# A change to a kernel

A Trainium2 kernel in raw Bass. Each change is traced through the code before it is run; then its result is given, and at the end why.

## The inputs

From the reference program:

~~~python
D_MODEL = 1024
BATCH = 1
SEQ = 256
DEPTH = 2
M_HEADS = 4
M_HEAD_DIM = 64
M_WIDTH = M_HEADS * M_HEAD_DIM
A_HEADS = 8
A_HEAD_DIM = 64
A_WIDTH = A_HEADS * A_HEAD_DIM
S_GROUPS = 16
S_GROUP_DIM = 16
S_WIDTH = S_GROUPS * S_GROUP_DIM
S_STATE = 64
D_MIX = M_WIDTH + A_WIDTH + S_WIDTH
CONV_K = 4
M_CHUNK = 64
MOBA_BLOCK = 256
MOBA_TOPK = 3
MOBA_QCHUNK = 32
ROPE_THETA = 500000.0
ROPE_DIM = A_HEAD_DIM // 4
N_GROUPS = 4
EXPERTS_PER_GROUP = 8
N_EXPERTS = N_GROUPS * EXPERTS_PER_GROUP
EXPERT_TOPK = 2
D_EXPERT = 512
DISPATCH_BLOCK = 128
EPS = 1e-6
COL_SIZES = [M_WIDTH, M_WIDTH, M_WIDTH, M_WIDTH, M_HEADS, M_HEADS,
             A_WIDTH, A_WIDTH, A_WIDTH,
             S_WIDTH]
D_IN = int(sum(COL_SIZES))
COL_SPLITS = [int(c) for c in np.cumsum(COL_SIZES)[:-1]]
kernel_name = "hymba_style_mlstm_moba_s5_hmoe"
F32 = jnp.float32
~~~

The reference program's inputs, by name, type and shape:

~~~text
x: float32 [1, 256, 1024]
norm1_g: float32 [2, 1024]
w_in: float32 [2, 1024, 2824]
m_bias_i: float32 [2, 4]
m_bias_f: float32 [2, 4]
m_conv_w: float32 [2, 4, 512]
m_conv_b: float32 [2, 512]
m_out_g: float32 [2, 4, 64]
a_q_g: float32 [2, 64]
a_k_g: float32 [2, 64]
a_out_g: float32 [2, 8, 64]
s_a_re: float32 [2, 16, 64]
s_a_im: float32 [2, 16, 64]
s_b_re: float32 [2, 16, 64, 16]
s_b_im: float32 [2, 16, 64, 16]
s_c_re: float32 [2, 16, 16, 64]
s_c_im: float32 [2, 16, 16, 64]
s_d: float32 [2, 16, 16]
s_log_dt: float32 [2, 16]
s_glu_w: float32 [2, 256, 256]
s_glu_b: float32 [2, 256]
s_out_g: float32 [2, 16, 16]
w_out: float32 [2, 1024, 1024]
norm2_g: float32 [2, 1024]
r_group_w: float32 [2, 1024, 4]
r_group_b: float32 [2, 4]
r_expert_w: float32 [2, 1024, 32]
r_expert_b: float32 [2, 32]
e_w_gate: float32 [2, 32, 1024, 512]
e_w_up: float32 [2, 32, 1024, 512]
e_w_down: float32 [2, 32, 512, 1024]
~~~

## The kernel

This version passes the check below. Parts that the changes do not touch are left out, as marked.

~~~python
import math
from contextlib import ExitStack
from functools import partial
import numpy as np
import concourse.bass as bass
from concourse import mybir
L = 2
T = 256
D = 1024
P = 128
NT = T // P
KD = D // P
DIN = 2824
MH, AH, HD = 4, 8, 64
SG, SH, SS = 16, 16, 64
ST = SG * SS // P
NE, DE = 32, 512
KF = DE // P
UT = 32
PAIR = 2 * UT
NPAIR = NE // 2
MAXN = 32
Q = 4
NCH = T // Q
NQ = NCH + Q
NTILE = 11
TILE = 4096
GAP = 8
EPS = 1e-6
NEG = -1e30
MASKED = -2.0 ** 100
LARGE = 2.0 ** 63
TURN = 6.283185
ROUND = 12582912.0
GRID = 3072.0
# ... lines 36 to 39 left out
ALU = mybir.AluOpType
ACT = mybir.ActivationFunctionType
X = mybir.AxisListType.X
C_IDENT = 0
C_MQK = 128
C_BEFORE = 256
C_ONES = 384
C_BLK = 512
C_CMASK = 640
C_T = 768
C_TT = C_T + PAIR + 1
C_COS = C_TT + NQ
C_SIN = C_COS + NT * 8
C_GID = C_SIN + NT * 8
C_P = C_GID + NE
C_EPS = C_P + 1
C_MHALF = C_EPS + 1
NC = C_MHALF + 2
C_SEL = NC
R_CW, R_CB, R_MG, R_AG, R_SG, R_SD, R_GB, R_LR, R_LI, R_DT = 0, 16, 20, 22, 26, 28, 30, 32, 40, 48
NR = 56
def halves(a):
    bits = np.ascontiguousarray(a.astype(np.float32)).view(np.uint32)
    assert not (bits & 0xffff).any()
    return (bits[:, 0::2] >> 16 | bits[:, 1::2]).astype(np.uint32).view(np.float32)
def constants():
    c = np.zeros((P, NC + MH * P), np.float32)
# ... lines 67 to 82 left out
    for h in range(MH):
        c[h, C_SEL + P * h:C_SEL + P * h + P] = 1
    c[:, C_GID:C_GID + NE] = np.arange(NE) // 8
    c[:, C_P] = p
    c[:, C_EPS] = EPS
    c[:, C_MHALF:C_MHALF + 2] = -0.5
    return c
def build(nc, out, consts, x, norm1_g, w_in, m_bias_i, m_bias_f, m_conv_w, m_conv_b, m_out_g, a_q_g, a_k_g, a_out_g,
          s_a_re, s_a_im, s_b_re, s_b_im, s_c_re, s_c_im, s_d, s_log_dt, s_glu_w, s_glu_b, s_out_g, w_out, norm2_g,
          r_group_w, r_group_b, r_expert_w, r_expert_b, e_w_gate, e_w_up, e_w_down):
    with ExitStack() as ctx:
        def sb(name, shape, dt=F32):
            return ctx.enter_context(nc.sbuf_tensor(name, shape, dt))
        def sem(name):
            return ctx.enter_context(nc.semaphore(name))
        flat = sb("ring", [P, NTILE * TILE + GAP + 2 * T])
        def tile(t, o=0, n=TILE):
            a = TILE * t + (GAP if t == NTILE - 1 else 0) + o
            return flat[:, a:a + n]
        def over(t, o, shape):
            n = math.prod(shape)
            names = " ".join(f"x{i}" for i in range(len(shape)))
            sizes = {f"x{i}": n for i, n in enumerate(shape)}
            return tile(t, o, n).rearrange(f"p ({names}) -> p {names}", **sizes)
        cst = sb("cst", [P, NC])
        xres = sb("xres", [P, NT, D])
        xs = over(7, 0, (NT, D))
        hT = sb("hT", [P, KD, T])
        late = NTILE * TILE + GAP
        mixT = flat[:, late - 6 * T:late + 2 * T].rearrange("p (k t) -> p k t", k=KD)
        small = sb("small", [P, 330])
# ... lines 114 to 145 left out
        probT = over(0, 1024, (2, 512))
        vm = flat[:, TILE * (NTILE - 1):TILE * (NTILE - 1) + NT * MH * (HD + 1)]
        v65 = vm[:, :].rearrange("p (j h d) -> p j h d", j=NT, h=MH)
        so = over(10, 512, (NT, T))
# ... lines 150 to 152 left out
        bT = mixT[:, :, :].rearrange("p k t -> p (k t)").rearrange("p (r i n) -> p r i n", r=2, i=ST)
        ctl = sb("ctl", [1, 2 + 2 * NPAIR], I32)
        past = sb("past", [1, 2])
        idx = sb("idx", [P, 2, NT, 8], U32)
# ... lines 157 to 162 left out
        gr = [xs[0:MH, i // 3, T + T * (i % 3):2 * T + T * (i % 3)] for i in range(6)]
        work = hT[:, :, :].rearrange("p k t -> p (k t)")
        xTe = work[:, 0:512].rearrange("p (k s) -> p k s", k=KD)
        Y = work[:, 512:1024]
        hTe = work[:, 1024:1280].rearrange("p (c s) -> p c s", c=2)
        hitT = work[:, 1280:1536].rearrange("p (j t) -> p j t", j=NT)
        es = work[:, 1536:1792]
        hx = work[:, 1792:2048]
        hit = scr[:, 0:128].rearrange("p (j s) -> p j s", j=NT)
        hitw = scr[:, 128:384].rearrange("p (j h s) -> p j h s", j=NT, h=2)
        rows_g = mixT[:, 6:8, :].rearrange("p k t -> p (k t)")
        hit2 = scr[:, 384:640].rearrange("p (a j s) -> p a j s", a=2, j=NT)
        hit3 = scr[:, 640:896].rearrange("p (a j s) -> p a j s", a=2, j=NT)
        rt = so[:, :, :].rearrange("p j n -> p (j n)")
        rv = vm[:, 0:512]
        PS = ctx.enter_context(nc.psum_tensor("PS", [P, 8, 512], F32))
        ident = cst[:, C_IDENT:C_IDENT + P]
        ones = cst[:, C_ONES:C_ONES + P]
        eps = cst[:, C_EPS:C_EPS + 1]
        s_cst = sem("constants_in")
        s_x = sem("x_in")
        s_gain = sem("gains_in")
        s_par = [sem(f"{k}_in") for k in ("rows", "s5_and_head_weights", "router_weights", "glu_weights_and_selectors")]
        NPAR = (10, 8, 4, 2)
        s_win = [sem(f"w_in_{c}") for c in range(6)]
        s_wo = sem("w_out_in")
        s_tile = [sem(f"expert_tile_in_{t}") for t in range(NTILE)]
        s_pj = sem("projected")
        s_xad = sem("residual_added")
        s_xca = sem("residual_copied_by_scalar")
        s_xcv = sem("residual_copied_by_vector")
        s_half = [sem(f"last_down_half_in_{u}") for u in range(2)]
        s_rs = sem("row_scales")
        s_dg = sem("row_scales_diagonal")
        s_rsp = sem("row_scales_spread")
        s_rsb = sem("row_scales_by_feature")
        s_xT = sem("xs_turned")
        s_hTv = sem("hT_by_vector")
        s_hTa = sem("hT_by_scalar")
        s_dr = sem("log_steps_spread")
        s_pcp = sem("columns_turned")
        s_pc = sem("columns_ready")
        s_cm = sem("C_masked")
        s_cTp = sem("C_turned")
        s_cT = sem("CT_ready")
        s_bb = sem("B_discrete")
        s_bTp = sem("B_turned")
        s_bT = sem("BT_ready")
        s_dt = sem("steps_exponent")
        s_lr = sem("decay_exponents")
        s_mag = sem("decays_ready")
        s_frac = sem("phases_ready")
        s_zr = sem("mixer_buffers_cleared")
        s_u4 = sem("u_by_steps_in")
        s_cA = sem("C_with_powers")
        s_tp = sem("taps_product")
        s_tap = sem("taps_ready")
        s_td = sem("taps_applied")
        s_tab = sem("tables_ready")
        s_uT = sem("uT_ready")
        s_cv = sem("conv_filled")
        s_cy = sem("conv_done")
        s_ce = sem("conv_log")
# ... lines 226 to 252 left out
        s_qT = sem("qkT_ready")
# ... lines 254 to 305 left out
        s_dd = sem("pair_down_product")
        s_used = (s_gd, s_ud, s_dd)
        s_hw = sem("pair_weighted_hits")
        s_eg = sem("pair_gate_exp")
# ... lines 310 to 316 left out
        def sc(o, n=ST):
            return small[:, o:o + n]
        ss, rs, nrs = sc(0, 2), sc(2, 2), sc(4, 2)
        phih, phil, dtc, fr, fi, den, t0, t1 = (sc(16 + 8 * i) for i in range(8))
# ... lines 321 to 348 left out
        mk = rt[:, 256:384].rearrange("p (a j n) -> p a j n", a=2, j=NT)
        mks = rt[:, 384:448].rearrange("p (j n) -> p j n", j=NT)
        rnk = rv[:, 0:64].rearrange("p (j n) -> p j n", j=NT)
        cnt = rv[:, 64:96]
        nu = rv[:, 96:128].rearrange("p (i u) -> p i u", u=2)
        npass = rv[:, 128:144]
        pend = rv[:, 144:160]
        pst = rv[:, 160:192].rearrange("p (i u) -> p i u", u=2)
        fr32 = rv[:, 192:256].rearrange("p (j n) -> p j n", j=NT)
        rtm = rv[:, 256:384].rearrange("p (a j n) -> p a j n", a=2, j=NT)
        upr = rt[0:1, 160:176]
        C_NP, C_PASS = 1, 1 + NPAIR
        c_tot, c_p0 = ctl[0:1, 0:1], ctl[0:1, C_PASS:C_PASS + 1]
        x_v = x.rearrange("b (j p) d -> p (b j) d", p=P)
        out_v = out.rearrange("b (j p) d -> p (b j) d", p=P)
        win_v = w_in.rearrange("l (p k) n -> l p k n", k=KD)
        wo_v = w_out.rearrange("l (k p) n -> l p k n", p=P)
        we_v = [w.rearrange("l e (p k) f -> (l e) p (k f)", p=P) for w in (e_w_gate, e_w_up, e_w_down)]
        CH = [[(2568, 256), (1024, 8)], [(1032, 512)], [(1544, 512)], [(2056, 512)], [(0, 512)], [(512, 512)]]
        def wchunk(c):
            w = sum(n for _, n in CH[c])
            t = (8, 9, 0, 1, 2, 3)[c]
            return tile(t, 0, KD * w).rearrange("p (k n) -> p k n", k=KD)
        wout = flat[:, 8 * TILE:10 * TILE].rearrange("p (k n) -> p k n", k=KD)
        NLOAD = 3 * NE
        def expert_of(n):
            return 2 * (n // 6) + n % 2
        def kind_of(n):
            return n % 6 // 2
        def arrivals(l, n):
            t = n % NTILE
            return t, 16 * (l * len(range(t, NLOAD, NTILE)) + n // NTILE + 1)
        def at(ap, l):
            return ap[bass.ds(l, 1)]
        block = ctx.enter_context(nc.Block())
        def wait_apart(eng, s, value):
            if isinstance(value, int):
                eng.wait_ge(s, value)
                return
            value = eng.to_reg(value)
            eng.wait_ge(s_cst, 16)
            eng.wait_ge(s, value)
        QK_BANK = (6, 7, 6, 7)
        OUT_BANK = (2, 7, 3, 5)
        def unit(u):
            if u < 2:
                return 0, P, range(u, AH, 2)
            h0 = (0, 4, 1, 5)[u - 2]
            return 1, T, range(h0, h0 + 3, 2)
        def xads(n, j):
            return 4 * (n // 2) + 2 * j + 2
        def wait_rows(eng, n, j):
            if n == 0:
                eng.wait_ge(s_x, 16)
            elif n % 2:
                eng.wait_ge(s_xad, xads(n, j))
            else:
                eng.wait_ge((s_xca, s_xcv)[j], n)
        def load_small(eng, l, groups=(0, 1, 2)):
            n = [0, 0, 0, 0]
            def par(dst, src, g=0):
                n[g] += 1
                if g in groups:
                    eng.dma_start(dst, src).then_inc(s_par[g], 16)
            def row(r, src, k):
                par(rows[r:r + k, :], src)
            row(R_LR, at(s_a_re, l).rearrange("l (i a) s -> (l i) (a s)", a=2), ST)
            row(R_LI, at(s_a_im, l).rearrange("l (i a) s -> (l i) (a s)", a=2), ST)
            par(ldt[:, 0:2], at(s_log_dt, l).rearrange("l (i a) -> (l i) a", a=2))
            row(R_CW, at(m_conv_w, l).rearrange("l j (c p) -> (l j c) p", p=P), 16)
            row(R_CB, at(m_conv_b, l).rearrange("l (c p) -> (l c) p", p=P), 4)
            row(R_MG, at(m_out_g, l).rearrange("l (c h) d -> (l c) (h d)", h=2), 2)
            row(R_AG, at(a_out_g, l).rearrange("l (c h) d -> (l c) (h d)", h=2), 4)
            row(R_SG, at(s_out_g, l).rearrange("l (c h) d -> (l c) (h d)", h=8), 2)
            row(R_SD, at(s_d, l).rearrange("l (c h) d -> (l c) (h d)", h=8), 2)
            row(R_GB, at(s_glu_b, l).rearrange("l (c p) -> (l c) p", p=P), 2)
            par(bi[:, 0:1], at(m_bias_i, l).rearrange("l h -> h l"), 1)
            par(bi[:, 1:2], at(m_bias_f, l).rearrange("l h -> h l"), 1)
            for r, (b, c) in enumerate(((s_b_re, s_c_re), (s_b_im, s_c_im))):
                par(cmat[:, r], at(c, l).rearrange("l (c g) h s -> (l g h) c s", c=2), 1)
                par(bmat[:, r], at(b, l).rearrange("l (i a) s h -> (l a s) i h", a=2), 1)
            par(qkg[:, 0, :], at(a_q_g, l).broadcast_to([P, HD]), 1)
            par(qkg[:, 1, :], at(a_k_g, l).broadcast_to([P, HD]), 1)
            par(gluw[:, :, :], at(s_glu_w, l).rearrange("l (c p) n -> (l p) c n", p=P), 3)
            par(sel[0:MH, :, :].rearrange("p h n -> p (h n)"), consts[0:MH, C_SEL:C_SEL + MH * P], 3)
            par(rw[:, :, 0:4], at(r_group_w, l).rearrange("l (p k) n -> (l p) k n", k=KD), 2)
            par(rw[:, :, 4:36], at(r_expert_w, l).rearrange("l (p k) n -> (l p) k n", k=KD), 2)
            par(rb[:, 0:4], at(r_group_b, l).broadcast_to([P, 4]), 2)
            par(rb[:, 4:36], at(r_expert_b, l).broadcast_to([P, NE]), 2)
            assert tuple(n) == NPAR, n
        def parameters(eng, g, l):
            eng.wait_ge(s_par[g], 16 * NPAR[g] * (l + 1))
        @block.sync
        def _(sp):
            def load_matrix(l, n):
                t = n % NTILE
                sp.dma_start(tile(t), we_v[kind_of(n)][l * NE + expert_of(n)]).then_inc(s_tile[t], 16)
            def load_chunk(c, l):
                a = 0
                for c0, n in CH[c]:
                    sp.dma_start(wchunk(c)[:, :, a:a + n], at(win_v, l)[0, :, :, c0:c0 + n]).then_inc(s_win[c], 16)
                    a += n
            for c in range(6):
                load_chunk(c, 0)
            load_small(sp, 0, (3,))
            def layer(l, last):
                sp.wait_ge(s_uT, l + 1)
                for k in range(Q):
                    for m in range(4):
                        sp.dma_start(u4[32 * k:32 * k + 32, m::4, :], uT[32 * m:32 * m + 32, :, Q - 1 - k, :]).then_inc(s_u4, 16)
                sp.wait_ge(s_pj, 12 * l + 4)
                sp.dma_start(wout, at(wo_v, l)[0]).then_inc(s_wo, 16)
                for n in range(3):
                    sp.wait_ge(s_pj, 12 * l + (8 + 2 * n))
                    load_matrix(l, 1 + n)
                sp.wait_ge(s_z, l + 1)
                sp.wait_ge(s_pv, 6 * l + 6)
                sp.wait_ge(s_on, 2 * l + 2)
                load_matrix(l, 0)
                sp.wait_ge(s_onT, 2 * l + 2)
                load_matrix(l, 6)
                sp.wait_ge(s_mixm, l + 1)
                load_matrix(l, 4)
                load_matrix(l, 5)
                sp.wait_ge(s_np, MH * l + MH)
                load_matrix(l, 7)
                sp.wait_ge(s_op, 4 * l + 4)
                load_matrix(l, 8)
                load_matrix(l, 9)
                wait_apart(sp, s_ctl, l + 1)
                load_matrix(l, 10)
                if not last:
                    load_small(sp, l + 1, (0,))
                def tile_free(n):
                    m = n - NTILE
                    if m % 2 == 0:
                        c = C_PASS + 1 + m // 6
                        done = sp.value_load(ctl[0:1, c:c + 1], min_val=1, max_val=L * MAXN)
                        wait_apart(sp, s_used[kind_of(m)], done)
                for n in range(NTILE, NLOAD):
                    tile_free(n)
                    if n < NLOAD - 2:
                        load_matrix(l, n)
                for half in range(2):
                    for n in range(NLOAD - 2, NLOAD):
                        sp.dma_start(tile(n % NTILE, 2048 * half, 2048),
                                     we_v[kind_of(n)][l * NE + expert_of(n), :, 2048 * half:2048 * half + 2048]
                                     ).then_inc(s_tile[n % NTILE] if half else s_half[n % 2], 16)
                if not last:
                    for c, n in enumerate((96, 97, 99, 100, 101, 102)):
                        tile_free(n)
                        load_chunk(c, l + 1)
                    load_small(sp, l + 1, (3,))
            for l in range(L):
                layer(l, l == L - 1)
            for h in range(2):
                for j in range(NT):
                    sp.wait_ge((s_xca, s_xcv)[j], 2 * (L - 1) + h + 1)
                    c = slice(512 * h, 512 * h + 512)
                    sp.dma_start(out_v[:, j, c], xres[:, j, c]).then_inc(s_out, 16)
            sp.wait_ge(s_out, 16 * 4)
        @block.gpsimd
        def _(pool):
            load_small(pool, 0, (1, 2))
            for l in range(L):
                if l:
                    pool.wait_ge(s_moe, 4 * l)
                pool.memset(v65[:, :, :, HD], 1.0).then_inc(s_zr, 1)
                pool.memset(bb[:, :, :, :, :], 0.0).then_inc(s_zr, 1)
                pool.memset(taps, 0.0).then_inc(s_zr, 1)
                if l + 1 < L:
                    pool.wait_ge(s_ctl, l + 1)
                    load_small(pool, l + 1, (1, 2))
        @block.scalar
        def _(act):
            def rows_gathered(gath, gs, n):
                act.wait_ge(gath, n + 1)
                act.copy(rows_g, PS[:, 0, :]).then_inc(gs, 1)
            def one_pass(n):
                act.wait_ge(s_gd, n + 1)
                act.activation(es, PS[:, 1, 0:256], ACT.Exp, scale=-1.0).then_inc(s_eg, 1)
                rows_gathered(s_gath, s_gs, n)
                act.wait_ge(s_hps, n + 1)
                act.copy(hTe.rearrange("p c s -> p (c s)"), PS[:, 2, 256:512]).then_inc(s_hte, 1)
                act.wait_ge(s_dd, n + 1)
                act.copy(Y, PS[:, 3, :]).then_inc(s_ys, 1)
# ... lines 535 to 553 left out
            def log_term(out_, in_):
                act.activation(out_, in_, ACT.Abs)
                act.drain()
                act.activation(out_, out_, ACT.Exp, scale=-1.0)
                act.drain()
                return act.activation(out_, out_, ACT.Ln, bias=1.0)
            act.dma_start(cst[:, :], consts[:, 0:NC]).then_inc(s_cst, 16)
            act.dma_start(xres[:, :, :], x_v).then_inc(s_x, 16)
# ... lines 562 to 567 left out
            for l in range(L):
# ... lines 569 to 593 left out
                def qk_out(a, j):
                    n = 2 * a + j
                    act.wait_ge(s_pj, 12 * l + (3 + n))
                    bank = PS[:, (2, 3, 0, 1)[n], :]
                    act.activation(qk[:, j, a, :], bank, ACT.Copy, scale=rs[:, j:j + 1])
                    if a:
                        act.wait_ge(s_qn, 4 * l + (j + 1))
                    act.activation(sqr[:, j, :], bank, ACT.Square, scale=rs[:, j:j + 1]).then_inc(s_aq, 1)
                def rms(out_, in_, w):
                    act.activation(out_, in_, ACT.Ln, bias=eps, scale=1.0 / w)
                    act.drain()
                    return act.activation(out_, out_, ACT.Exp, scale=-0.5)
                def qkT_out(n):
                    a, j = n // 2, n % 2
                    act.wait_ge(s_qTp, 4 * l + (n + 1))
                    act.copy(qkT[:, a, :, P * j:P * j + P],
                             PS[:, QK_BANK[n], :].rearrange("p (c t) -> p c t", c=4)).then_inc(s_qT, 1)
                def av_out(j):
                    act.wait_ge(s_pj, 12 * l + (7 + j))
                    act.activation(av[:, j, :], PS[:, 2 + j, :], ACT.Copy, scale=rs[:, j:j + 1]).then_inc(s_av, 1)
                def vo_out(j):
                    act.wait_ge(s_pj, 12 * l + (11 + j))
                    act.activation(v65[:, j, :, 0:HD], PS[:, j, 0:256].rearrange("p (h d) -> p h d", h=MH), ACT.Copy,
                                   scale=rs[:, j:j + 1]).then_inc(s_vm, 1)
                    act.activation(so[:, j, :], PS[:, j, 256:512], ACT.Exp, scale=nrs[:, j:j + 1]).then_inc(s_oe, 1)
                def softmax_exp(u):
                    j, w, hs = unit(u)
                    act.wait_ge(s_mx, 6 * l + (u + 1))
                    if u >= 2:
                        act.wait_ge(s_pTp, 6 * l + (u - 1))
                    for i, h in enumerate(hs):
                        last = act.activation(prob[:, u % 2, w * i:w * i + w], PS[:, 6 + u % 2, w * i:w * i + w], ACT.Exp,
                                              bias=amx[:, j, h:h + 1], scale=qsc[:, j, h:h + 1],
                                              accum_out=ars[:, j, h:h + 1])
                    last.then_inc(s_pr, 1)
                def rms_heads(j):
                    act.wait_ge(s_osq, 2 * l + (j + 1))
                    rms(oss[:, j, :], oss[:, j, :], HD).then_inc(s_ors, 1)
                def decay_exp(h):
                    act.wait_ge(s_dp, MH * l + (h + 1))
                    if h >= 2:
                        act.wait_ge(s_pm, MH * l + (h - 1))
                    act.activation(dec[:, h % 2, 0:256], PS[:, 6, 0:256], ACT.Exp, bias=aT[:, 0, 0, h:h + 1])
                    act.activation(dec[:, h % 2, 256:384], PS[:, 6, 256:384], ACT.Exp,
                                   bias=aT[:, 1, 0, h:h + 1]).then_inc(s_de, 1)
                def sigmoid(ready, e, l):
                    act.wait_ge(ready, l + 1)
                    act.activation(e, e, ACT.Ln, bias=1.0)
                    act.drain()
                    return act.activation(e, e, ACT.Exp, scale=-1.0)
                qk_out(0, 0)
                qk_out(0, 1)
# ... lines 646 to 658 left out
                for m in range(4):
                    r = slice(32 * m, 32 * m + 32)
                    last = act.copy(taps[r, :, :, r], PS[r, 6, 0:256].rearrange("p (a k h) -> p a k h", a=2, k=Q))
                last.then_inc(s_tap, 1)
# ... lines 663 to 710 left out
                wait_apart(act, s_ctl, l + 1)
                total = act.value_load(c_tot, min_val=NPAIR, max_val=MAXN - 1)
                p0 = act.value_load(c_p0, min_val=0, max_val=(L - 1) * (MAXN - 1))
                with act.Fori(0, total) as q:
                    one_pass(p0 + q)
# ... lines 716 to 720 left out
        def _(dve):
            V = nc.vector
# ... lines 723 to 726 left out
            def bcast(ap, n):
                return ap.unsqueeze(len(ap.shape)).broadcast_to(list(ap.shape) + [n])
            def norm_rows(l, gi):
                n = 2 * l + gi
                dve.wait_ge(s_gain, 32 * L)
                for j in range(NT):
                    dve.wait_ge(s_xT, 4 * n + 2 * j + 1)
                    V.tensor_tensor(hT[:, 0:4, P * j:P * j + P], PS[:, 2 * j, :].rearrange("p (k t) -> p k t", k=4),
                                    bcast(gT[:, l, gi, 0:4], P), ALU.mult).then_inc(s_hTv, 1)
            def rows_turned(l, turned, xte, n):
                dve.wait_ge(turned, n + 1)
                V.tensor_tensor(xTe, PS[:, 0, :].rearrange("p (k s) -> p k s", k=KD), bcast(gT[:, l, 1, :], PAIR),
                                ALU.mult).then_inc(xte, 1)
            iota = cst[:, C_T:C_T + PAIR]
            def row_hits(ready, slots, place):
                for j in range(NT):
                    for a in range(2):
                        V.tensor_scalar(hit3[:, a, j, :], slots, place[:, a, j:j + 1], rs[:, j:j + 1], ALU.is_equal,
                                        ALU.mult)
                V.drain()
                V.tensor_tensor(hit, hit3[:, 0], hit3[:, 1], ALU.add).then_inc(ready, 1)
            def hits(ready):
                row_hits(ready, iota, sh)
                V.tensor_scalar(sh, sh, -float(PAIR), None, ALU.add)
                V.drain()
# ... lines 752 to 776 left out
            for l in range(L):
# ... lines 778 to 888 left out
                for a in range(2):
                    r = slice(64 * a, 64 * a + 64)
                    V.tensor_tensor(bb[r, 0, :, :, a, :].rearrange("p i k h -> p k i h"), pq[0][r], pq[1][r], ALU.subtract)
                    last = V.tensor_tensor(bb[r, 1, :, :, a, :].rearrange("p i k h -> p k i h"), pq[2][r], pq[3][r],
# ... lines 893 to 908 left out
                def squares(n):
                    a, j = n // 2, n % 2
                    dve.wait_ge(s_aq, 4 * l + (n + 1))
                    V.tensor_reduce(qss[:, j, a, :], sqr[:, j, :].rearrange("p (h d) -> p h d", h=AH), X,
                                    ALU.add).then_inc(s_qn, 1)
                squares(0)
# ... lines 915 to 931 left out
                def rotated(n):
                    a, j = n // 2, n % 2
                    v = qk[:, j, a, :].rearrange("p (h d) -> p h d", h=AH)
                    if a:
                        V.tensor_tensor(v, v, bcast(qss[:, j, a, :], HD), ALU.mult)
                        V.drain()
                    V.tensor_tensor(v, v, qkg[:, a, :].unsqueeze(1).broadcast_to([P, AH, HD]), ALU.mult)
                    V.drain()
                    cs = cst[:, C_COS + 8 * j:C_COS + 8 * j + 8].unsqueeze(1).broadcast_to([P, AH, 8])
                    sn = cst[:, C_SIN + 8 * j:C_SIN + 8 * j + 8].unsqueeze(1).broadcast_to([P, AH, 8])
                    w = scr[:, 0:256].rearrange("p (n h d) -> p n h d", n=4, h=AH)
                    V.tensor_tensor(w[:, 0], v[:, :, 0:8], cs, ALU.mult)
                    V.tensor_tensor(w[:, 1], v[:, :, 8:16], sn, ALU.mult)
# ... lines 945 to 969 left out
                    V.tensor_tensor(s5p[:, n], a, s5w[:, b], ALU.mult)
                V.drain()
                V.tensor_tensor(xst[:, 0, :, 1:], s5p[:, 0, :, 0:NCH - 1], s5p[:, 1, :, 0:NCH - 1], ALU.subtract)
                V.tensor_tensor(xst[:, 1, :, 1:], s5p[:, 2, :, 0:NCH - 1], s5p[:, 3, :, 0:NCH - 1],
                                ALU.add).then_inc(s_X, 1)
                dve.wait_ge(s_qr, l + 1)
                V.tensor_scalar(qsc, qss[:, :, 0, :], 0.125, None, ALU.mult)
                rotated(2)
                rotated(3)
                for c in range(4):
                    if c % 2 == 0:
                        dve.wait_ge(s_pj, 12 * l + (9 + c // 2))
                        V.tensor_tensor(conv[:, c:c + 2, 3:T + 3], PS[:, c // 2, :].rearrange("p (a t) -> p a t", a=2),
                                        rsb.unsqueeze(1).broadcast_to([P, 2, T]), ALU.mult).then_inc(s_cv, 1)
                        V.drain()
                    V.tensor_scalar(qkm[:, c, :], conv[:, c, 0:T], pc[:, R_CW + c:R_CW + c + 1],
                                    pc[:, R_CB + c:R_CB + c + 1], ALU.mult, ALU.add)
                yd = ydir.rearrange("p (a s c) -> p a s c", a=2, s=Q)
                dve.wait_ge(s_td, l + 1)
                for c in range(2):
                    V.scalar_tensor_tensor(yd[:, c], uT[:, c, :, :], pc[:, R_SD + c:R_SD + c + 1],
                                           PS[:, 4, T * c:T * c + T].rearrange("p (s c) -> p s c", s=Q), ALU.mult, ALU.add)
                for k in range(1, 4):
                    V.drain()
                    for c in range(4):
                        last = V.scalar_tensor_tensor(qkm[:, c, :], conv[:, c, k:k + T],
                                                      pc[:, R_CW + 4 * k + c:R_CW + 4 * k + c + 1], qkm[:, c, :],
                                                      ALU.mult, ALU.add)
                last.then_inc(s_cy, 1)
                def maxima(u):
                    j, w, hs = unit(u)
                    h = slice(hs.start, hs.stop, 2)
                    m = amx[:, j, h]
                    dve.wait_ge(s_as, 6 * l + (u + 1))
                    V.tensor_reduce(m, PS[:, 6 + u % 2, :].rearrange("p (h k) -> p h k", k=w), X, ALU.max)
                    V.drain()
                    V.scalar_tensor_tensor(m, m, -1.0, qsc[:, j, h], ALU.mult, ALU.mult).then_inc(s_mx, 1)
                def turned(u):
                    dve.wait_ge(s_pTp, 6 * l + (u + 1))
                    if u >= 2:
                        dve.wait_ge(s_pv, 6 * l + (u - 1))
                    V.tensor_copy(probT[:, u % 2, :], PS[:, 5, :]).then_inc(s_pT, 1)
                def heads(j):
                    dve.wait_ge(s_pv, 6 * l + (2 if j == 0 else 6))
                    dve.wait_ge(s_pr, 6 * l + (2 if j == 0 else 6))
                    V.reciprocal(ars[:, j, :], ars[:, j, :])
                    V.drain()
                    o = qk[:, j, 0, :].rearrange("p (h d) -> p h d", h=AH)
                    V.tensor_tensor(o, PS[:, 2 + j, :].rearrange("p (h d) -> p h d", h=AH), bcast(ars[:, j, :], HD), ALU.mult)
                    V.drain()
                    V.tensor_tensor(osq, qk[:, j, 0, :], qk[:, j, 0, :], ALU.mult)
                    V.drain()
                    V.tensor_reduce(oss[:, j, :], osq.rearrange("p (h d) -> p h d", h=AH), X,
                                    ALU.add).then_inc(s_osq, 1)
                def scaled(j):
                    dve.wait_ge(s_ors, 2 * l + (j + 1))
                    o = qk[:, j, 0, :].rearrange("p (h d) -> p h d", h=AH)
                    V.tensor_tensor(o, o, bcast(oss[:, j, :], HD), ALU.mult).then_inc(s_on, 1)
                def m_weights(h):
                    dve.wait_ge(s_de, MH * l + (h + 1))
                    dve.wait_ge(s_sp, MH * l + (h + 1))
                    if h >= 1:
                        dve.wait_ge(s_np, MH * l + h)
                    V.scalar_tensor_tensor(pm, PS[:, 4, 0:384], 0.125, dec[:, h % 2, :], ALU.mult,
                                           ALU.mult).then_inc(s_pm, 1)
# ... lines 1035 to 1072 left out
                def heads_turned(j):
                    dve.wait_ge(s_onT, 2 * l + (j + 1))
                    V.tensor_tensor(mixT[:, 2:6, P * j:P * j + P],
                                    PS[:, (4, 5)[j], :].rearrange("p (c t) -> p c t", c=4),
                                    bcast(pc[:, R_AG:R_AG + 4], P), ALU.mult).then_inc(s_mixa, 1)
# ... lines 1078 to 1123 left out
                for n in range(4):
                    j, h = n // 2, n % 2
                    dve.wait_ge(s_op, 4 * l + (n + 1))
                    r = slice(512 * h, 512 * h + 512)
                    V.tensor_tensor(xres[:, j, r], xres[:, j, r], PS[:, OUT_BANK[n], :], ALU.add).then_inc(s_xad, 1)
                V.drain()
# ... lines 1130 to 1148 left out
                V.drain()
                gid = cst[:, C_GID:C_GID + NE].unsqueeze(1).broadcast_to([P, NT, NE])
                V.tensor_tensor(elp, gid, gsel.broadcast_to([P, NT, NE]), ALU.not_equal)
                V.drain()
                V.scalar_tensor_tensor(elp, elp, NEG, lg[:, :, 4:36], ALU.mult, ALU.add)
# ... lines 1154 to 1165 left out
                V.reciprocal(pgs, pgs)
                iota_e = cst[:, C_T:C_T + NE].unsqueeze(1).broadcast_to([P, NT, NE])
                for a in range(2):
                    V.tensor_tensor(mk[:, a], iota_e, eid[:, :, a:a + 1].broadcast_to([P, NT, NE]), ALU.is_equal)
                V.drain()
                V.tensor_tensor(mks, mk[:, 0], mk[:, 1], ALU.add).then_inc(s_mk, 1)
# ... lines 1172 to 1214 left out
                V.drain()
                V.tensor_tensor(rnk, rnk, rv[:, 160:192].unsqueeze(1).broadcast_to([P, NT, NE]), ALU.add)
                V.drain()
                for a in range(2):
# ... lines 1219 to 1227 left out
                V.tensor_copy(c_tot, pend[0:1, NPAIR - 1:NPAIR])
                V.tensor_copy(ctl[:, C_NP:C_NP + NPAIR], npass[0:1, :])
                V.drain()
                V.tensor_copy(past[:, 0:1], upr[:, NPAIR - 1:NPAIR])
                V.tensor_copy(ctl[:, C_PASS + 1:C_PASS + 1 + NPAIR], upr).then_inc(s_ctl, 1)
                wait_apart(dve, s_ctl, l + 1)
                total = dve.value_load(c_tot, min_val=NPAIR, max_val=MAXN - 1)
                p0 = dve.value_load(c_p0, min_val=0, max_val=(L - 1) * (MAXN - 1))
                rows_turned(l, s_rT0, s_xte0, l)
                with dve.Fori(0, total) as q:
# ... lines 1238 to 1243 left out
        def _(pe):
            def turn_xs(l, gi, meanwhile=lambda: None):
                n = 2 * l + gi
                for j in range(NT):
                    wait_rows(pe, n, j)
                    if n and n % 2 == 0:
                        pe.wait_ge(s_xcv, n - 1)
                    for k in range(KD):
                        last = pe.transpose(PS[:, 2 * j + k // 4, P * (k % 4):P * (k % 4) + P], xres[:, j, k::KD], ident)
                        if k % 4 == 3:
                            last.then_inc(s_xT, 1)
            def turned_xs(l, gi, j):
                n = 2 * l + gi
                pe.wait_ge(s_hTv, 2 * n + j + 1)
                pe.wait_ge(s_hTa, 2 * n + j + 1)
            def gather(ready):
                for j in range(NT):
                    for h in range(2):
                        last = pe.matmul(PS[64 * h:64 * h + 64, 0, :], hit[:, j, :], xres[:, j, 512 * h:512 * h + 512],
                                         start=j == 0, stop=j == NT - 1)
                last.then_inc(ready, 1)
            def turn_gathered(ready):
                for k in range(KD):
                    for h in range(2):
                        r = slice(64 * h, 64 * h + 64)
                        last = pe.matmul(PS[r, 0, PAIR * k:PAIR * k + PAIR], rows_g[r, k::KD], ident[r, r], start=True,
                                         stop=True)
                last.then_inc(ready, 1)
            def combine(n):
                pe.wait_ge(s_ys, n + 1)
                for h in range(2):
                    for j in range(NT):
                        r = slice(64 * h, 64 * h + 64)
                        pe.matmul(PS[:, 4 + 2 * j + h, :], hitT[r, j, :], Y[r, :], start=False, stop=False)
            def combine_last(n):
                pe.wait_ge(s_ys, n + 1)
                for h in range(2):
                    for j in range(NT):
                        r = slice(64 * h, 64 * h + 64)
                        pe.matmul(PS[:, 4 + 2 * j + h, :], hitT[r, j, :], Y[r, :], start=False,
                                  stop=True).then_inc(s_moe, 1)
            def one_pass(l, n, i):
                last_pair = i == NPAIR - 1
                def weights(kind):
                    for u in range(2):
                        t, count = arrivals(l, 6 * i + 2 * kind + u)
                        pe.wait_ge(s_tile[t], count)
                        yield tile(t)
                def in_product(kind, bank):
                    w = [t.rearrange("p (k n c) -> p k n c", k=KD, c=KF) for t in weights(kind)]
                    for k in range(KD):
                        for h in range(2):
                            for u in range(2):
                                o = 64 * h + UT * u
                                last = pe.matmul(PS[o:o + UT, bank, 0:256], xTe[:, k, UT * u:UT * u + UT],
                                                 w[u][:, k, :, 2 * h:2 * h + 2], start=k == 0, stop=k == KD - 1)
                    last.then_inc(s_used[kind], 1)
                pe.wait_ge(s_xte0, l + 1)
                pe.wait_ge(s_xte, n + 1)
                in_product(0, 1)
                combine(n)
                in_product(1, 2)
                pe.wait_ge(s_hit, n + 1)
                gather(s_gath)
                pe.wait_ge(s_h, n + 1)
                for c in range(2):
                    last = pe.transpose(PS[:, 2, T + P * c:T + P * c + P], hx[:, c::2], ident)
                last.then_inc(s_hps, 1)
                pe.wait_ge(s_hw, n + 1)
                for j in range(NT):
                    last = pe.transpose(PS[:, 1, T + P * j:T + P * j + P],
                                        hitw[:, j, :, :].rearrange("p h s -> p (h s)"), ident)
                last.then_inc(s_wt, 1)
                wait_apart(pe, s_gs, n + 1)
                turn_gathered(s_rT)
                if last_pair:
                    for u in range(2):
                        pe.wait_ge(s_half[u], 16 * l + 16)
                    w = [tile((NLOAD - 2 + u) % NTILE).rearrange("p (k n) -> p k n", k=KF) for u in range(2)]
                else:
                    w = [t.rearrange("p (k n) -> p k n", k=KF) for t in weights(2)]
                pe.wait_ge(s_hte, n + 1)
                for c in range(KF):
                    if last_pair and c == 2:
                        for t in weights(2):
                            pass
                    for h in range(2):
                        for u in range(2):
                            o = 64 * h + UT * u
                            hc = 64 * (c // 2) + UT * u
                            last = pe.matmul(PS[o:o + UT, 3, :], hTe[:, c % 2, hc:hc + UT],
                                             w[u][:, c, 512 * h:512 * h + 512], start=c == 0, stop=c == KF - 1)
                last.then_inc(s_dd, 1)
                pe.wait_ge(s_wpt, n + 1)
            pe.sem_inc(s_ys, 1)
            pe.sem_inc(s_xte, 1)
            pe.wait_ge(s_cst, 16)
            for l in range(L):
                turn_xs(l, 0)
                parameters(pe, 0, l)
                pe.transpose(PS[:, 7, 0:R_DT], rows[:, :], ident[0:R_DT, 0:R_DT])
                pe.wait_ge(s_dr, l + 1)
                pe.transpose(PS[:, 7, R_DT:NR], ldts, ident[0:ST, 0:ST]).then_inc(s_pcp, 1)
                turned_xs(l, 0, 0)
                turned_xs(l, 0, 1)
                def by_feature(bank, half, c, col):
                    for k in range(KD):
                        last = pe.matmul(PS[:, bank, T * half:T * half + T], wchunk(c)[:, k, col:col + P], hT[:, k, :],
                                         start=k == 0, stop=k == KD - 1)
                    return last
                def by_token(j, bank, c, ks=range(KD)):
                    for k in ks:
                        last = pe.matmul(PS[:, bank, :], hT[:, k, P * j:P * j + P], wchunk(c)[:, k, 0:512],
                                         start=k == 0, stop=k == KD - 1)
                    return last
                pe.wait_ge(s_win[0], 32 * l + 32)
                by_feature(0, 0, 0, 0)
                by_feature(0, 1, 0, P).then_inc(s_pj, 1)
                for k in range(KD):
                    for g in range(2):
                        last = pe.matmul(PS[32 * g:32 * g + MH, 1, 0:T], wchunk(0)[:, k, 256 + MH * g:256 + MH * g + MH],
                                         hT[:, k, :], start=k == 0, stop=k == KD - 1)
                last.then_inc(s_pj, 1)
                pe.wait_ge(s_dg, l + 1)
# ... lines 1368 to 1417 left out
                def turn_qk(n):
                    a, j = n // 2, n % 2
                    pe.wait_ge(s_qkn, 4 * l + (n + 1))
                    if n == 0:
                        pe.wait_ge(s_tap, l + 1)
                    elif n == 1:
                        pe.wait_ge(s_gT, l + 1)
                    else:
                        pe.wait_ge(s_qT, 4 * l + (n - 1))
                    for c in range(4):
                        last = pe.transpose(PS[:, QK_BANK[n], P * c:P * c + P], qk[:, j, a, P * c:P * c + P], ident)
                    last.then_inc(s_qTp, 1)
# ... lines 1430 to 1456 left out
                def decay(h):
                    if h:
                        pe.wait_ge(s_de, MH * l + h)
                    else:
                        pe.wait_ge(s_pr, 6 * l + 5)
                    for o, t0_, n in ((0, 0, T), (T, P, P)):
                        pe.matmul(PS[:, 6, o:o + n], sel[0:MH, h, :],
                                  gr[5][:, t0_:t0_ + n], start=True, stop=False)
                        last = pe.matmul(PS[:, 6, o:o + P], mask, one16, start=False, stop=True)
                    last.then_inc(s_dp, 1)
                def score(h):
                    if h == 0:
                        pe.wait_ge(s_qkm, l + 1)
                        pe.wait_ge(s_mixa, 2 * l + 1)
                    r = slice(64 * (h % 2), 64 * (h % 2) + 64)
                    for o, s0, t0_, n in ((0, 0, 0, T), (T, P, P, P)):
                        last = pe.matmul(PS[:, 4, o:o + n], qkm[r, 2 + h // 2, s0:s0 + P],
                                         qkm[r, h // 2, t0_:t0_ + n], start=True, stop=True)
                    last.then_inc(s_sp, 1)
                def vo_part(n):
                    j = n // 2
                    if n == 0:
                        pe.wait_ge(s_win[5], 16 * l + 16)
                    if n % 2 == 0:
                        pe.wait_ge(s_cv, 2 * l + (j + 1))
                    last = by_token(j, j, 5, range(4 * (n % 2), 4 * (n % 2) + 4))
                    if n % 2 == 1:
                        last.then_inc(s_pj, 1)
                def m_values(h):
                    if h == 0:
                        pe.wait_ge(s_oe, 2 * l + 2)
                    pe.wait_ge(s_pm, MH * l + (h + 1))
                    w = HD + 1
                    pe.matmul(PS[:, 0, w * h:w * h + w], pm[:, 0:P], v65[:, 0, h, :], start=True, stop=True)
                    pe.matmul(PS[:, 1, w * h:w * h + w], pm[:, P:T], v65[:, 0, h, :], start=True, stop=False)
                    pe.matmul(PS[:, 1, w * h:w * h + w], pm[:, T:T + P], v65[:, 1, h, :], start=False,
                              stop=True).then_inc(s_np, 1)
                def scores(u):
                    j, w, hs = unit(u)
                    if u >= 2:
                        pe.wait_ge(s_pr, 6 * l + (u - 1))
                    else:
                        pe.wait_ge(s_qT, 4 * l + 4)
                    for i, h in enumerate(hs):
                        r = slice(64 * (h % 2), 64 * (h % 2) + 64)
                        pe.matmul(PS[:, 6 + u % 2, w * i:w * i + w], qkT[r, 0, h // 2, P * j:P * j + P],
                                  qkT[r, 1, h // 2, 0:w], start=True, stop=False)
                        last = pe.matmul(PS[:, 6 + u % 2, w * i + w - P:w * i + w], one16, mask, start=False, stop=True)
                    last.then_inc(s_as, 1)
                def turn_probs(u):
                    pe.wait_ge(s_pr, 6 * l + (u + 1))
                    if u == 0:
                        pe.wait_ge(s_ge, l + 1)
                    else:
                        pe.wait_ge(s_pT, 6 * l + u)
                    for i in range(4):
                        last = pe.transpose(PS[:, 5, P * i:P * i + P], prob[:, u % 2, P * i:P * i + P], ident)
                    last.then_inc(s_pTp, 1)
                def values(u):
                    j, w, hs = unit(u)
                    pe.wait_ge(s_pT, 6 * l + (u + 1))
                    for i, h in enumerate(hs):
                        for k in range(w // P):
                            last = pe.matmul(PS[:, 2 + j, HD * h:HD * h + HD], probT[:, u % 2, w * i + P * k:w * i + P * k + P],
                                             av[:, k, HD * h:HD * h + HD], start=k == 0, stop=k == w // P - 1)
                    last.then_inc(s_pv, 1)
# ... lines 1523 to 1547 left out
                def turn_heads(j):
                    pe.wait_ge(s_on, 2 * l + (j + 1))
                    if j == 0:
                        pe.wait_ge(s_glx, l + 1)
                    for c in range(4):
                        last = pe.transpose(PS[:, (4, 5)[j], P * c:P * c + P], qk[:, j, 0, P * c:P * c + P], ident)
                    last.then_inc(s_onT, 1)
                def out_part(n, ks):
                    j, h = n // 2, n % 2
                    if 2 in ks:
                        pe.wait_ge(s_mixa, 2 * l + (j + 1))
                    if 6 in ks:
                        pe.wait_ge(s_mixs, l + 1)
                    for k in ks:
                        last = pe.matmul(PS[:, OUT_BANK[n], :], mixT[:, k, P * j:P * j + P],
                                         wout[:, k, 512 * h:512 * h + 512], start=k == 2, stop=k == 1)
                    return last
                decay(0)
                values(3)
# ... lines 1567 to 1603 left out
                def busy(n):
                    for k in range(n):
                        pe.matmul(PS[:, 4 + 2 * (k % 2), :], ident, cst[:, 0:512], start=True, stop=True)
# ... lines 1607 to 1617 left out
                bef = cst[:, C_BEFORE:C_BEFORE + P]
                pe.matmul(PS[:, 1, 0:NE], bef, mks[:, 0, :], start=True, stop=True)
                pe.matmul(PS[:, 1, NE:2 * NE], ones, mks[:, 0, :], start=True, stop=False)
                pe.matmul(PS[:, 1, NE:2 * NE], bef, mks[:, 1, :], start=False, stop=True)
                pe.matmul(PS[:, 1, 2 * NE:3 * NE], ones, mks[:, 0, :], start=True, stop=False)
                pe.matmul(PS[:, 1, 2 * NE:3 * NE], ones, mks[:, 1, :], start=False, stop=True).then_inc(s_rk, 1)
                for j in range(NT):
                    for h in range(2):
# ... lines 1626 to 1631 left out
                for i in range(NPAIR):
                    passes = pe.value_load(ctl[0:1, C_NP + i:C_NP + i + 1], min_val=1, max_val=MAXN // 2)
                    past_n = pe.value_load(ctl[0:1, C_PASS + i:C_PASS + i + 1], min_val=0, max_val=L * MAXN)
                    with pe.Fori(0, passes) as q:
                        one_pass(l, past_n + q, i)
                n = pe.value_load(ctl[0:1, C_PASS + NPAIR:C_PASS + NPAIR + 1], min_val=1, max_val=L * MAXN)
                combine_last(n)
_INS = ["x", "norm1_g", "w_in", "m_bias_i", "m_bias_f", "m_conv_w", "m_conv_b", "m_out_g", "a_q_g", "a_k_g", "a_out_g",
        "s_a_re", "s_a_im", "s_b_re", "s_b_im", "s_c_re", "s_c_im", "s_d", "s_log_dt", "s_glu_w", "s_glu_b", "s_out_g",
        "w_out", "norm2_g", "r_group_w", "r_group_b", "r_expert_w", "r_expert_b", "e_w_gate", "e_w_up", "e_w_down"]
def kernel(**inputs):
# ... lines 1643 to 1650 left out
    args = [nc.dram_tensor(name, a.shape, _mybir.dt.from_np(a.dtype), kind="ExternalInput").ap()
            for name, a in arrays.items()]
    out = nc.dram_tensor("out_0_dram", (1, T, D), _mybir.dt.float32, kind="ExternalOutput").ap()
    build(nc, out, *args)
    r = _run(nc, [arrays], core_ids=[0])
    return r.results[0]["out_0_dram"]
~~~

## The check

Each version is built for the chip and then run in the instruction-level simulator with its race detector on. The run must end, and the outputs must be finite and agree with the reference within bounds. A version can fail by a data race, a semaphore race, a deadlock, NaN or inf, wrong values, a read of memory that it has not written, or a refusal by the build. The simulator fills memory that was never written with NaN and refuses most reads of bytes that still belong to an earlier tile.

## Change 1, to the kernel above

~~~diff
--- before.py
+++ after.py
@@ -392,9 +392,8 @@
         OUT_BANK = (2, 7, 3, 5)
         def unit(u):
             if u < 2:
-                return 0, P, range(u, AH, 2)
-            h0 = (0, 4, 1, 5)[u - 2]
-            return 1, T, range(h0, h0 + 3, 2)
+                return 0, P, range(4 * u, 4 * u + 4)
+            return 1, T, range(2 * (u - 2), 2 * (u - 2) + 2)
         def xads(n, j):
             return 4 * (n // 2) + 2 * j + 2
         def wait_rows(eng, n, j):
@@ -998,7 +997,7 @@
                 last.then_inc(s_cy, 1)
                 def maxima(u):
                     j, w, hs = unit(u)
-                    h = slice(hs.start, hs.stop, 2)
+                    h = slice(hs.start, hs.stop)
                     m = amx[:, j, h]
                     dve.wait_ge(s_as, 6 * l + (u + 1))
                     V.tensor_reduce(m, PS[:, 6 + u % 2, :].rearrange("p (h k) -> p h k", k=w), X, ALU.max)
~~~

### Trace

1. Hunk 1 changes `unit(u)`. Units 0,1 were heads (0,2,4,6) and (1,3,5,7), and become (0..3) and (4..7). Units 2..5 were (0,2), (4,6), (1,3), (5,7), and become (0,1), (2,3), (4,5), (6,7). It touches banks `6 + u % 2`, `prob`, `probT`, `amx`, `ars`, and the head columns of banks 2 and 3. Hunk 2 changes the slice in `maxima` from step 2 to step 1. No semaphore, tile or shape is added.

2. Do all heads still get covered? For j=0, units 0,1 give 0..7 once. For j=1, units 2..5 give 0..7 once. Widths are 4×128 = 512 and 2×256 = 512 columns, exactly one bank each. Coverage holds.

3. Does `maxima` write what `softmax_exp` reads? For u=1, `hs` is range(4,8), so the slice is 4:8, four results from `(h k)` with k=128. For u=5, `hs` is range(6,8), so the slice is 6:8, two results with k=256. `softmax_exp` takes `amx[:, j, h:h + 1]` and `qsc[:, j, h:h + 1]` for the same h and block i. The indices agree.

4. Do the counts still match the data? `heads(0)` waits for `s_pv` and `s_pr` at 6l+2, after units 0 and 1, which fill heads 0..7 of `ars[:, 0]` and bank 2. `heads(1)` waits for 6l+6. Neither boundary moves, and increments stay one per unit. No wait loses its producer.

5. Does `values(u)` damage a neighbour's sum? Unit 2 writes head 0 with k=0 `start`, then k=1 without it, and only then starts head 1 at columns 64..127. The second start clears the bank's bits, but head 0 is already finished and its data remain. Unit 3 likewise leaves columns 0..127 alone. Accumulation survives.

6. Are the score inputs correct? `qkT[r, 0, h // 2, ...]` with `r = slice(64 * (h % 2), ...)` selects h=1 as rows 64..127 of block 0 and h=3 as rows 64..127 of block 1. Both operands use the same r, and `s_qT >= 4l + 4` covers all four transposed parts. Values are right for every head.

7. What happens to row tiles within a bank? Before, unit 0 used only rows 0..63 for its score products and unit 1 only rows 64..127; units 2,3 were even and 4,5 odd. Now unit 0 issues into bank 6: head 0 from rows 0..63, head 1 from rows 64..127, head 2 from 0..63, head 3 from 64..127. Each output covers all four quadrants. Unit 2 does the same with heads 0 and 1 at 256 columns each.

8. Is there a wait between heads 0 and 1? The `for i, h in enumerate(hs)` loop has none; only `last.then_inc(s_as, 1)` follows it. The Trainium skill's PSUM page says two TensorE writes from different row tiles of one tiling mode into one bank and quadrant raise PSUM_COLLISION, and that software must synchronise them. These writes differ in row tile and share bank and quadrants.

9. Does the mask product separate them? Between heads stands `pe.matmul(..., one16, mask, start=False, stop=True)`. The definitions of `one16` and `mask` are not printed. Their use in both operand orders suggests 128-row matrices, an identity and a mask. If so, this product spans both row halves and could keep the two 64-row products from overlapping. The tensor engine page says MATMULs start and complete in program order, yet measures different row tiles starting about 4 ns apart. No stated rule makes a full-height product a synchronisation between row tiles. The question remains partly open.

10. How do neighbouring routines treat the same hazard? `combine` uses rows `64 * h` and bank `4 + 2 * j + h`, so each bank sees one row half. `turn_gathered` pairs each row half with its own output quadrants. Successive units on bank 6, such as 2 then 4, are separated by the `s_pr` wait. The new score loop alone, among the printed ones, alternates halves in one bank and the same quadrants with no semaphore.

11. Weighing: indexing, counts, accumulation and values all close. The one exposed fault is the row-tile alternation in banks 6 and 7, first met by heads 0 and 1 of unit 0 in layer 0. The intervening mask product may order them, which leaves a real chance of a pass. The expected failure is a PSUM bank conflict reported as a data race.

Verdict before the run: it fails with a data race (chance of passing: 40 in 100).

### Result

The version failed with a data race.

~~~text
PsumBankConflict: PSUM bank conflict (core 0): PE WRITE(PS) and the earlier PE WRITE(PS) both use PSUM bank 6, partitions 0-31, and nothing orders them: the earlier instruction is PE instruction #277 and engine PE is only synchronized with PE instructions through #212. PSUM collision: two Tensor Engine matmuls from different row tiles (stationary operands at SBUF partitions 0 and 64, tiling mode 64x128) write the same PSUM bank quadrant (partitions 0-127 and 0-127) without ordering. The PE array runs different row tiles of one tiling mode concurrently; on trn2 this is NRT error 1004 (PSUM_COLLISION) at 4 or more fp32 columns per matmul and silently wrong sums at 1-2 columns.
Prior Instruction I-3278 :  PE Matmult wait:S[qkT_ready]>=4 out=[dt.float32@PS_set+3072:[[4096, 128], [1, 128]]] in=[dt.float32@ring_set+27648:[[45576, 64], [1, 128]], dt.float32@ring_set+26624:[[45576, 64], [1, 128]]] start_tensor_calc=True stop_tensor_calc=False tile_size=(64, 128) tile_position=(0, 0) 
Current Instruction I-3280 :  PE Matmult out=[dt.float32@PS_set+3200:[[4096, 128], [1, 128]]] in=[dt.float32@ring_set+2944512:[[45576, 64], [1, 128]], dt.float32@ring_set+2943488:[[45576, 64], [1, 128]]] start_tensor_calc=True stop_tensor_calc=False tile_size=(64, 128) tile_position=(64, 0) 
~~~

## Trying a fix

Steps 7 and 8 found this fault: I-3278 is head 0 of unit 0 at tile_position (0, 0), I-3280 head 1 at (64, 0), both in bank 6. The mask product does not order them. Each later head of a unit needs a completion wait.

~~~diff
--- before.py
+++ after.py
@@ -252,4 +252,5 @@
         s_qTp = sem("qk_turned")
         s_qT = sem("qkT_ready")
+        s_rowhalf = sem("head_scored_within_unit")
         s_as = sem("a_scores")
         s_mx = sem("a_maxima")
@@ -1499,7 +1500,11 @@
                     for i, h in enumerate(hs):
                         r = slice(64 * (h % 2), 64 * (h % 2) + 64)
+                        if i:
+                            pe.wait_ge(s_rowhalf, 10 * l + min(3 * u, u + 4) + i)
                         pe.matmul(PS[:, 6 + u % 2, w * i:w * i + w], qkT[r, 0, h // 2, P * j:P * j + P],
                                   qkT[r, 1, h // 2, 0:w], start=True, stop=False)
                         last = pe.matmul(PS[:, 6 + u % 2, w * i + w - P:w * i + w], one16, mask, start=False, stop=True)
+                        if i < len(hs) - 1:
+                            last.then_inc(s_rowhalf, 1)
                     last.then_inc(s_as, 1)
                 def turn_probs(u):
~~~

Each mask product except a unit's last increments s_rowhalf, and the next head waits for it, so the earlier row tile has finished. Units contribute 3, 3, 1, 1, 1, 1 increments, ten per layer, which gives bases 0, 3, 6, 7, 8, 9 for units issued in order, as the s_as counts already require. Successive units of a bank keep their s_pr wait. The remaining risk is a dependence in left-out lines on the old head order. Chance of passing: 88 in 100.

The patched version passed the check.

The run bears out the patch: with a wait on `s_rowhalf` before each later head of a unit, the check passes and no second fault shows; the patched version was not run on a chip. Adjacent heads always differ in row half, so no added wait is idle. The grouping is kept. What goes is any overlap that adjacent heads' products may have had. The calls of `scores` are in left-out lines, so the order of the units, on which the bases rest, is inferred from the counts. That the mask product "does not order them" is shown for the checker alone.

## Why change 1 failed

The rule that decides the case comes from the Trainium skill's PSUM page and from the message: two row tiles of one tiling mode must not write one bank and quadrant unordered, and TensorE program order does not count as ordering.

Before the change, `range(u, AH, 2)` and `h0 = (0, 4, 1, 5)[u - 2]` gave every unit one parity, and the `s_pr` wait ordered the units that share a bank.

At 128 columns, page and message give error 1004 on trn2 for unordered row tiles. Whether the product in between keeps them apart on silicon is not run, so whether change 1 would fail on a chip is unclear.

The trace in hindsight. The forecast was right. Steps 7 and 8 decided it.

Step 10 claims too much when it says that the new score loop alone alternates halves in one bank and the same quadrants with no semaphore. The printed `score(h)` also takes its rows from `h % 2` and writes bank 4 over all four quadrants for every head. Its only waits are under `if h == 0`, and the lines that call it for the later heads are left out, so what orders those heads cannot be read here.

Step 9 guesses the shapes of `one16` and `mask`, whose definitions are left out. The failing run settles its doubt for the checker, which still reports the pair, but not for the chip.

The recounts of coverage, slices, widths and semaphore counts in steps 2 to 6 hold.

To carry over. When a change alters which SBUF rows the matmuls into a bank take, list the row tile of each matmul per PSUM bank and quadrant.
